# A change to a kernel

A Trainium2 kernel in Tile. Each change is traced through the code before it is run; then its result is given, and at the end why.

## The inputs

From the reference program:

~~~python
D_MODEL = 1024
BATCH = 1
SEQ = 256
DEPTH = 2
DEC_BATCH = 1
DEC_SEQ = 1024
PAST_LEN = 512
GRID_W = 64
NORM_EPS = 1e-6
N_EVEN = (DEPTH + 1) // 2
N_ODD = DEPTH // 2
N_MOD = 6
D_FF = 4 * D_MODEL
GDN_HEADS = 4
GDN_DK = 128
GDN_DV = 128
GDN_CHUNK = 64
QKV_CONV_W = 3
GDN_QK_W = GDN_HEADS * GDN_DK
GDN_V_W = GDN_HEADS * GDN_DV
QKV_W = 2 * GDN_QK_W + GDN_V_W
SC_WIDTH = D_MODEL - GDN_V_W
SC_CONV_W = 3
EV_SPLITS = (QKV_W, GDN_V_W, 2 * GDN_HEADS, 2 * GDN_HEADS, SC_WIDTH, SC_WIDTH, SC_WIDTH)
EV_IN = sum(EV_SPLITS)
EV_OUT = GDN_V_W + SC_WIDTH
ATT_HEADS = 8
ATT_KV_HEADS = 2
ATT_GROUP = ATT_HEADS // ATT_KV_HEADS
ATT_HD = 64
ATT_Q_W = ATT_HEADS * ATT_HD
ATT_KV_W = ATT_KV_HEADS * ATT_HD
WINDOW = 128
ATT_BLOCK = 128
ROPE_BASE = 10000.0
NEG_INF = -1e30
RWKV_HEADS = 8
RWKV_HD = 64
RWKV_W = RWKV_HEADS * RWKV_HD
W_LORA = 64
A_LORA = 64
G_LORA = 128
GN_EPS = 64e-5
RWKV_SPLITS = (RWKV_W, RWKV_W, RWKV_W, 2 * W_LORA, 2 * A_LORA, G_LORA)
F32 = jnp.float32
~~~

The reference program's inputs, by name, type and shape:

~~~text
x_prompt: float32 [1, 256, 1024]
x_sample: float32 [1, 1024, 1024]
state_gdn_fwd: float32 [1, 1, 4, 128, 128]
state_gdn_bwd: float32 [1, 1, 4, 128, 128]
cache_attn_k: float32 [1, 1, 2, 512, 64]
cache_attn_v: float32 [1, 1, 2, 512, 64]
state_rwkv_fwd: float32 [1, 1, 8, 64, 64]
state_rwkv_bwd: float32 [1, 1, 8, 64, 64]
c: float32 [1, 1024]
c_ctx: float32 [1024]
mod_w: float32 [2, 1024, 6144]
mod_b: float32 [2, 6144]
norm_mix: float32 [2, 1024]
norm_mlp: float32 [2, 1024]
mlp_w1: float32 [2, 1024, 4096]
mlp_w2: float32 [2, 4096, 1024]
norm_final: float32 [1024]
ev_w_in: float32 [1, 1024, 3600]
ev_w_out: float32 [1, 1024, 1024]
gdn_conv: float32 [1, 3, 1536]
gdn_a_log: float32 [1, 2, 4]
gdn_dt_bias: float32 [1, 2, 4]
gdn_norm: float32 [1, 128]
sc_conv: float32 [1, 3, 512]
od_w_in: float32 [1, 1024, 2688]
od_w_out: float32 [1, 1024, 1024]
attn_sink: float32 [1, 8]
rwkv_mu: float32 [1, 2, 1920]
rwkv_w0: float32 [1, 2, 512]
rwkv_w_up: float32 [1, 2, 64, 512]
rwkv_a0: float32 [1, 2, 512]
rwkv_a_up: float32 [1, 2, 64, 512]
rwkv_g_up: float32 [1, 128, 512]
rwkv_k_k: float32 [1, 512]
rwkv_k_a: float32 [1, 512]
rwkv_r_k: float32 [1, 8, 64]
rwkv_ln_w: float32 [1, 512]
rwkv_ln_b: float32 [1, 512]
~~~

## The kernel

This version passes the check below. Parts that the changes do not touch are left out, as marked.

~~~python
import math
from contextlib import ExitStack
import numpy as np
import concourse.bass as bass
import concourse.tile as tile
from concourse import mybir
from concourse._compat import with_exitstack
F32 = mybir.dt.float32
F32R = mybir.dt.float32r
BF16 = mybir.dt.bfloat16
AF = mybir.ActivationFunctionType
ALU = mybir.AluOpType
PSUM = bass.MemoryType.PSUM
DRAM = bass.MemoryType.DRAM
P = 128
# ... lines 16 to 24 left out
def const_arrays():
# ... lines 26 to 28 left out
    c128 = {
        "ident": (r == c),
        "ones": np.ones((P, P)),
        "gt": (r > c),
        "lt": (r < c),
# ... lines 34 to 66 left out
def extra_arrays():
    _, a128, _, a64 = const_arrays()
    return {"c128": a128, "c64": a64, "cgm": gram_masks().reshape(P, -1), "crope": rope_tables().reshape(P, -1)}
@with_exitstack
def tile_kernel(ctx, tc, I, O):
    nc = tc.nc
    V, A, G, PE, SY = nc.vector, nc.scalar, nc.gpsimd, nc.tensor, nc.sync
# ... lines 74 to 83 left out
    def ps_t(nm):
        return state[nm].tile([P, 512], F32, tag=nm, name=nm)
# ... lines 86 to 89 left out
    def new_h(es):
        hpool = pool(es, "hpool", 2 * KB, side="right")
        return [(hpool.tile([P, T], F32R, tag="h", name="hhi"), hpool.tile([P, T], F32R, tag="h", name="hlo"))
                for _ in range(KB)]
    def new_x(es):
        xp_ = pool(es, "xpool", KB, side="right")
        return [xp_.tile([P, T], F32, tag="x", name="x") for _ in range(KB)]
    x_dram = dram.tile([KB, P, T], F32, name="x_dram")
    def spill_x(xt, after=None):
# ... lines 99 to 111 left out
    cnames, _, cnames64, _ = const_arrays()
# ... lines 113 to 116 left out
    C = {n: cst[:, k, :] for k, n in enumerate(cnames)}
    C.update({n: cst64[:, k, :] for k, n in enumerate(cnames64)})
    ident = C["ident"]
    def transpose(out, in_):
        PE.transpose(out, in_, ident)
# ... lines 122 to 145 left out
    def load_vec(gi, eng, pl):
# ... lines 147 to 154 left out
        ps = ps_m()
        PE.transpose(ps[:, :n], rows[:n, :], ident[:n, :n])
        V.tensor_copy(out=vt, in_=ps[:, :n])
# ... lines 158 to 169 left out
    def burst(calls, size):
        for i, (f, us) in enumerate(calls):
# ... lines 172 to 179 left out
    def chain(bi, us):
        grant["sum"] = grant.get("sum", 0.0) + us * grant["ratio"]
        if grant["sum"] >= grant["burst"]:
            mark(bi, grant.pop("sum"))
    def run_of(calls, us):
        last = None
        for f in calls:
            if last is None:
                bi = f()
            else:
                with tc.high_priority():
                    bi = f()
                behind(bi, last)
            chain(bi, us)
            last = bi
    def paced(bi, us):
# ... lines 196 to 199 left out
        tc.add_manual_dep(bi.ins, pace["marks"][pace["i"]][0],
                          mybir.DependencyInfo(mybir.DependencyClass.NoSync, mybir.DependencyReason.DATA),
                          reason="behind the chain")
# ... lines 203 to 206 left out
    def split(hi, lo, src, eng_hi=None, eng_lo=None):
        if (eng_hi or "a") == "a":
            A.activation(out=hi, in_=src, func=AF.Copy)
        else:
            V.tensor_copy(out=hi, in_=src)
        if (eng_lo or "g") == "g":
            G.tensor_tensor(out=lo, in0=src, in1=hi.bitcast(F32), op=ALU.subtract)
# ... lines 214 to 227 left out
    def dense_mm(ps, hl, hs, t0, N, order=range(KB)):
        for n, kb in enumerate(order):
            hi, lo = hs[kb]
            wh, wl = hl[:, 0, kb, :], hl[:, 1, kb, :]
            for i, (w, x) in enumerate(((wh, hi), (wh, lo), (wl, hi))):
                paced(PE.matmul(ps[:, :N], w, x[:, t0:t0 + N], start=(n + i == 0), stop=(n == KB - 1 and i == 2)),
                      N / 2400)
    def share(ps, hl, k0, hs, t0, N):
        for kb in range(4):
            hi, lo = hs[kb]
            wh, wl = hl[:, 0, k0 + kb, :], hl[:, 1, k0 + kb, :]
            for i, (w, x) in enumerate(((wh, hi), (wh, lo), (wl, hi))):
# ... lines 240 to 242 left out
    def conditions():
        load_vec(1, A, const)
        V.memset(scp, 0.0)
        for s, nm in enumerate(("c_ctx", "c")):
            th = cvec[:, s, :]
            A.activation(out=th, in_=vec[nm], func=AF.Tanh, scale=0.5)
# ... lines 249 to 251 left out
    def mod_set(wp, l, u):
        ps = ps_t("pm")
# ... lines 254 to 264 left out
        for b in range(4):
            PE.transpose(ps2[:, 64 * b:64 * b + 64], sb[:64, b * P:(b + 1) * P], ident[:64, :64])
# ... lines 267 to 284 left out
    def mod_vec(wp, ring, bank, l, c0, n, on_v, loads=None):
        acc = wp.tile([P, 2, n], F32, tag="acc", name="acc", bufs=1)
        for kb in range(KB):
            src = I["mod_w"][l, kb * P:(kb + 1) * P, c0:c0 + n]
            if on_v:
                w = state[ring].tile([P, n], F32, tag=ring, name="modw")
                SY.dma_start(out=w, in_=src)
                for s in range(2):
                    if kb == 0:
                        bi = V.tensor_scalar(out=acc[:, s], in0=w, scalar1=scp[:, kb, s:s + 1], scalar2=None, op0=ALU.mult)
                    else:
                        bi = V.scalar_tensor_tensor(out=acc[:, s], in0=w, scalar=scp[:, kb, s:s + 1], in1=acc[:, s],
# ... lines 297 to 299 left out
            else:
                w, ahead = next(loads)
                dst = w if kb else acc
                for s in (1, 0):
                    bi = A.activation(out=dst[:, s], in_=w[:, 0], func=AF.Copy, scale=scp[:, kb, s:s + 1])
                    if s and ahead is not None:
                        late(bi, ahead)
                if kb:
                    G.tensor_tensor(out=acc, in0=acc, in1=w, op=ALU.add)
# ... lines 309 to 316 left out
        ps = ps_t(bank)[:, :2 * m]
# ... lines 318 to 322 left out
        V.tensor_tensor(out=mods[l][:, j:j + m, :], in0=ps.rearrange("p (j s) -> p j s", s=2),
                        in1=vec["mod_b"][:, l * 48 + j:l * 48 + j + m].rearrange("p (j o) -> p j o", o=1).to_broadcast([P, m, 2]),
                        op=ALU.add)
    def sum32(pl):
        t = state["sum32"] = pl.tile([P, 32], F32, name="sum32", bufs=1)
        V.tensor_tensor(out=t, in0=ident[:, 0:32], in1=ident[:, 32:64], op=ALU.add)
        for a in (64, 96):
            V.tensor_tensor(out=t, in0=t, in1=ident[:, a:a + 32], op=ALU.add)
# ... lines 331 to 343 left out
    def pow_mhalf(out, in_):
        n = in_.free_size() if hasattr(in_, "free_size") else None
        G.tensor_tensor(out=out, in0=in_, in1=mhalf.to_broadcast(list(in_.shape)), op=ALU.pow)
    def t512():
        return state["t5"].tile([P, 512], F32, tag="t5", name="t5")
    def rstd_chunk(xt, hs, t0, N):
        nt = N // P
        with tc.high_priority():
            pst = ps_t("pn")
            acc = None
            for kb in range(KB):
                sq = state["sq"].tile([P, 512], F32, tag="sq", name="sq")[:, :N]
                A.activation(out=sq, in_=xt[kb][:, t0:t0 + N], func=AF.Square)
                if acc is not None:
                    (G if kb in (2, 5) else V).tensor_tensor(out=sq, in0=sq, in1=acc, op=ALU.add)
# ... lines 359 to 367 left out
    def norm(xt, hs, ab, sh):
        rss = [rstd_chunk(xt, hs, *CHUNKS[0][:2])]
        for ci, (t0, N, s) in enumerate(CHUNKS):
# ... lines 371 to 375 left out
            with tc.high_priority():
                for t in range(nt):
                    PE.matmul(pb[:, t * P:(t + 1) * P], rs[:, t:t + 1].to_broadcast([P, P]), ident,
# ... lines 379 to 391 left out
    def load_x(xp_, xt, chunks):
        for c0 in chunks:
# ... lines 394 to 397 left out
            for kb in range(0, KB, 2):
# ... lines 399 to 402 left out
                for k in range(2):
                    dst, src_ = xt[kb + k][:, c0 * P:c0 * P + 256], ps[:, 256 * k:256 * k + 256]
                    if k:
                        A.activation(out=dst, in_=src_, func=AF.Copy)
                    else:
                        V.tensor_copy(out=dst, in_=src_)
    def mlp(es, l, xt, hs, gate, side=()):
# ... lines 410 to 416 left out
        for g in range(FF // 256):
# ... lines 418 to 452 left out
            for _ in todo:
                pass
        es.close()
    def final(xt, hs):
        with ExitStack() as es:
            np_ = pool(es, "finp", 2)
            gb = np_.tile([P, D], F32, name="gfin", bufs=1)
            SY.dma_start(out=gb, in_=I["norm_final"].rearrange("(o d) -> o d", o=1).to_broadcast([P, D]))
# ... lines 461 to 477 left out
    def raw_tile(pool, name="raw", bufs=1):
        raw = pool.tile([P, T + 4], F32, tag="raw", name=name, bufs=bufs)
        G.memset(raw[:, 0:1], 0.0)
        G.memset(raw[:, TP + 1:TP + 3], 0.0)
        G.memset(raw[:, T + 3:T + 4], 0.0)
# ... lines 483 to 488 left out
    def conv_block(pool, hs, hl, out, w0, w1, w2, raw_bufs=1):
        raw = raw_tile(pool, bufs=raw_bufs)
        for t0, N, s in CHUNKS:
# ... lines 492 to 494 left out
            A.activation(out=raw[:, o:o + N], in_=ps[:, :N], func=AF.Copy)
            A.activation(out=out[:, t0:t0 + N], in_=ps[:, :N], func=AF.Copy, scale=w1)
        conv_side_taps(out, raw, w0, w2)
    mid = {}
    def even_mixer(hs):
# ... lines 500 to 504 left out
        mid.update(o=sp_o, s=sp_s)
# ... lines 506 to 508 left out
        with ExitStack() as es:
# ... lines 510 to 516 left out
            V.tensor_copy(out=identb, in_=ident)
            neg = []
            for d, nm in enumerate(("gt", "lt")):
# ... lines 520 to 525 left out
            def qkv(h, i):
# ... lines 527 to 530 left out
                for t0, N, s in CHUNKS:
                    th = t512()
                    A.activation(out=th[:, :N], in_=dst[:, t0:t0 + N], func=AF.Tanh, scale=0.5)
# ... lines 534 to 537 left out
                if i < 2:
                    ps = ps_t("pm")
                    for t0, N, s in CHUNKS:
# ... lines 541 to 543 left out
                        else:
                            G.tensor_tensor(out=sq[:, :N], in0=dst[:, t0:t0 + N], in1=dst[:, t0:t0 + N], op=ALU.mult)
# ... lines 546 to 553 left out
            def z_gate(j):
                hl = load_w(w_cols(wi, 1536 + j * P))
                zt_ = cp.tile([P, T], F32, tag="cv", name="zg", bufs=2)
                for t0, N, s in CHUNKS:
                    ps = ps_d()
                    dense_mm(ps, hl, hs, t0, N)
                    A.activation(out=zt_[:, t0:t0 + N], in_=ps[:, :N], func=AF.Tanh, scale=0.5)
# ... lines 561 to 565 left out
            def short_conv(j, i):
# ... lines 567 to 570 left out
                for t0, N, s in CHUNKS:
# ... lines 572 to 574 left out
                    if i == 0:
                        A.activation(out=raw[:, o:o + N], in_=ps[:, :N], func=AF.Copy)
# ... lines 577 to 582 left out
                if i == 1:
                    sc = sc_live["sc"] = cp.tile([P, T], F32, tag="cv", name="sc", bufs=2)
                    for t0, n, o in SEGS:
                        A.activation(out=sc[:, t0:t0 + n], in_=raw[:, t0 + o:t0 + o + n], func=AF.Copy, scale=stap(1, j))
# ... lines 587 to 598 left out
            def go_on():
                if next(calls) >= 9:
                    for _ in range(4):
# ... lines 602 to 626 left out
            SY.dma_start(out=alb, in_=I["gdn_a_log"].rearrange("e d h -> e (d h)").to_broadcast([P, 8]))
            SY.dma_start(out=dtb, in_=I["gdn_dt_bias"].rearrange("e d h -> e (d h)").to_broadcast([P, 8]))
            beta = gp.tile([P, NT, 8], F32, name="beta")
            A.activation(out=beta, in_=ba[:, :, 0:8], func=AF.Tanh, scale=0.5)
# ... lines 631 to 634 left out
            V.tensor_tensor(out=ga, in0=ba[:, :, 8:16], in1=dtb.rearrange("p (o c) -> p o c", o=1).to_broadcast([P, NT, 8]),
                            op=ALU.add)
            A.activation(out=gl, in_=ga, func=AF.Abs)
            A.activation(out=gl, in_=gl, func=AF.Exp, scale=-1.0)
            A.activation(out=gl, in_=gl, func=AF.Ln, bias=1.0)
            V.scalar_tensor_tensor(out=ga, in0=ga, scalar=0.0, in1=gl, op0=ALU.max, op1=ALU.add)
            V.scalar_tensor_tensor(out=ga, in0=ga, scalar=-1.0,
                                   in1=alb.rearrange("p (o c) -> p o c", o=1).to_broadcast([P, NT, 8]),
                                   op0=ALU.mult, op1=ALU.mult)
            ps = ps_t("pg")
            for d in range(2):
                gd = ga[:, :, 4 * d:4 * d + 4]
                for k, nm in enumerate((("le", "gt", "ones"), ("ge", "lt", "ones"))[d]):
# ... lines 648 to 661 left out
            bcast = lambda t, n: t.rearrange("p (o q) -> p o q", o=1).to_broadcast([P, n, t.shape[1]])
            def front(h):
# ... lines 664 to 683 left out
                for cs in PAIRS:
                    pair = range(cs.start, cs.stop, cs.step or 1)
                    Dd = []
                    for d in range(2):
                        gm = ge.tile([P, 2, P], F32, tag="gm", name="gm", bufs=1)
                        G.tensor_tensor(out=gm, in0=bcast(C[("le", "ge")[d]], 2),
                                        in1=ga[:, cs, 4 * d + h:4 * d + h + 1].to_broadcast([P, 2, P]), op=ALU.mult)
                        ps = ps_t("pg")
                        pv = ps[:, :256].rearrange("p (c q) -> p c q", q=P)
                        mark(PE.matmul(pv, C[("gt", "lt")[d]], gm, start=True, stop=False), 0.1)
# ... lines 694 to 698 left out
                    for c, ci in enumerate(pair):
# ... lines 700 to 702 left out
                    for c, ci in enumerate(pair):
# ... lines 704 to 710 left out
            def values(h, nk):
# ... lines 712 to 714 left out
                for cs in PAIRS:
                    pair = range(cs.start, cs.stop, cs.step or 1)
                    ps = ps_t("pg")
                    for c, ci in enumerate(pair):
                        mark(PE.transpose(ps[:, c * P:(c + 1) * P], k[:, ci], ident), 0.1)
                        mark(PE.transpose(ps[:, 256 + c * P:256 + (c + 1) * P], v[:, ci], ident), 0.1)
                    V.tensor_copy(out=kt[:, cs], in_=ps[:, :256].rearrange("p (c q) -> p c q", q=P))
                    for c, ci in enumerate(pair):
                        A.activation(out=vt[:, ci, :], in_=ps[:, 256 + c * P:256 + (c + 1) * P], func=AF.Copy,
                                     scale=nk[:, ci:ci + 1])
            def blocks(h):
                sub = ge.tile([80, 32, 32], F32, tag="sub", name="sub")
# ... lines 727 to 734 left out
                SY.dma_start(out=sub, in_=bo.rearrange("d q c j i -> (d q c) j i"))
                for kk in range(30, 0, -1):
                    nj, ni = kk, 31 - kk
                    js, is_ = slice(0, kk), slice(kk + 1, 32)
                    tmp = ge.tile([80, 256], F32, tag="gm", name="stmp", bufs=1)
                    tv = tmp[:, :nj * ni].rearrange("p (j i) -> p j i", i=ni)
                    V.tensor_tensor(out=tv, in0=sub[:, js, kk:kk + 1].to_broadcast([80, nj, ni]),
                                    in1=sub[:, kk:kk + 1, is_].to_broadcast([80, nj, ni]), op=ALU.mult)
                    V.tensor_tensor(out=sub[:, js, is_], in0=sub[:, js, is_], in1=tv, op=ALU.add)
                V.memset(sub.rearrange("p j i -> p (j i)")[:, 0:1024:33], 1.0)
                SY.dma_start(out=bi.rearrange("d q c j i -> (d q c) j i"), in_=sub)
                return bi
            def inverse(bi):
# ... lines 748 to 754 left out
                for d in range(2):
# ... lines 756 to 760 left out
                    for c0 in (0, 5):
# ... lines 762 to 776 left out
                        for b in (0, 64):
                            r = slice(b + 32 * d, b + 32 * d + 32)
                            A.activation(out=U[d][r, cs, b + i0:b + i0 + 32], func=AF.Copy,
                                         in_=psu[r, :320].rearrange("p (c i) -> p c i", i=64)[:, :, i0:i0 + 32])
                        G.memset(t64[o + 32 * d:o + 32 * d + 32, cs, i0:i0 + 32], 0.0)
# ... lines 782 to 784 left out
                for c0 in (0, 5):
# ... lines 786 to 791 left out
                    A.activation(out=zt, in_=psz[:, :320].rearrange("p (c i) -> p c i", i=64), func=AF.Copy)
# ... lines 793 to 796 left out
                    A.activation(out=U[0][0:64, c0:c0 + 5, 64:128], in_=psu[0:64, :320].rearrange("p (c i) -> p c i", i=64),
                                 func=AF.Copy)
                    A.activation(out=U[1][64:128, c0:c0 + 5, 0:64], in_=psu[64:128, :320].rearrange("p (c i) -> p c i", i=64),
                                 func=AF.Copy)
            def recur(h, br2, brd):
# ... lines 802 to 804 left out
                for s in range(2):
                    for d in range(2):
                        st = sm.tile([P, P], F32, tag=f"S{s}{d}", name=f"S{s}{d}", bufs=1)
                        if s == 0:
                            G.memset(st, 0.0)
# ... lines 810 to 813 left out
                def gstep(s, d, ci):
# ... lines 815 to 826 left out
                    A.activation(out=f, in_=p2, func=AF.Copy, scale=br2[:, d, ci:ci + 1])
# ... lines 828 to 832 left out
                    if ci not in seen:
                        seen.add(ci)
                        A.activation(out=ot[:, ci, :], in_=p1[:, P:2 * P], func=AF.Copy, scale=ex[:, d, 0, ci, h:h + 1])
# ... lines 836 to 848 left out
            def tail(h, ot, rq):
# ... lines 850 to 859 left out
                for c0 in range(0, NT, 2):
# ... lines 861 to 863 left out
                    for c in range(2):
                        if c:
                            A.activation(out=ot[:, c0 + c], in_=ot[:, c0 + c], func=AF.Copy, scale=so[:, c0 + c:c0 + c + 1])
# ... lines 867 to 870 left out
                    for c in range(2):
                        mark(PE.transpose(ps[:, c * P:(c + 1) * P], ot[:, c0 + c, :], ident), 0.3)
# ... lines 873 to 924 left out
            for _ in steps:
# ... lines 926 to 949 left out
    def odd_mixer(xt, hs, hes, xes, wes):
# ... lines 951 to 973 left out
        mid.update(a=sp_a, w=sp_w, e=sp_e)
        mid_tap = const.tile([P, 15], F32, name="mid_tap")
        V.tensor_tensor(out=mid_tap, in0=vec["mu"][:, 0:15], in1=vec["mu"][:, 15:30], op=ALU.add)
        V.tensor_scalar(out=mid_tap, in0=mid_tap, scalar1=-1.0, scalar2=1.0, op0=ALU.mult, op1=ALU.add)
        def rkv_j(b, w_):
            return (4 + b, b, 8 + b)[w_]
        def rkv_post(pl, b, w_, raw, bank):
            j = rkv_j(b, w_)
            for t0, N, s in CHUNKS:
# ... lines 983 to 985 left out
                A.activation(out=dst, in_=raw[:, o:o + N], func=AF.Copy, scale=mid_tap[:, j:j + 1])
# ... lines 987 to 991 left out
                else:
# ... lines 993 to 995 left out
                    for c in range(n):
                        paced(PE.transpose(ps[:, c * P:(c + 1) * P], dst[:, c * P:(c + 1) * P], ident), 0.13)
                    tm = pl.tile([P, 4, P], F32, tag="kk", name="tm", bufs=2)
                    A.activation(out=tm[:, :n], in_=ps[:, :N].rearrange("p (c q) -> p c q", q=P), func=AF.Copy)
                    SY.dma_start(out=sp_t[b, t0 // P:t0 // P + n].rearrange("c p q -> p c q"), in_=tm[:, :n])
                if w_ == 0:
                    kk = pl.tile([P, 512], F32, tag="kk", name="kk", bufs=2)[:, :N]
                    A.activation(out=kk, in_=dst, func=AF.Copy, scale=vec["k_k"][:, b:b + 1])
                    sq = pl.tile([P, 512], F32, tag="sq", name="sq", bufs=1)[:, :N]
                    G.tensor_tensor(out=sq, in0=kk, in1=kk, op=ALU.mult)
# ... lines 1006 to 1016 left out
                    for c in range(n):
                        for h in range(2):
                            paced(PE.matmul(ps[64 * h:64 * h + 64, c * P:(c + 1) * P],
                                            rn2[:, c, h:h + 1].to_broadcast([P, 64]), ident, start=True, stop=True), 0.15)
                    V.tensor_tensor(out=kk, in0=kk, in1=ps[:, :N], op=ALU.mult)
                    SY.dma_start(out=sp_r[b][:, 2, sl], in_=kk)
        with ExitStack() as es:
# ... lines 1024 to 1027 left out
            def rotate(t, c0, N):
                tmp = oq.tile([P, 512], F32, tag="rot", name="rot", bufs=2)
                V.stream_shuffle(out=tmp[:, :N], in_=t[:, :N], mask=SHUF)
                G.tensor_tensor(out=tmp[:, :N], in0=tmp[:, :N], in1=rope[:, 1, c0:c0 + N], op=ALU.mult)
                V.tensor_tensor(out=t[:, :N], in0=t[:, :N], in1=rope[:, 0, c0:c0 + N], op=ALU.mult)
                V.tensor_tensor(out=t[:, :N], in0=t[:, :N], in1=tmp[:, :N], op=ALU.add)
            def spill_split(t, dst, t0, N):
# ... lines 1035 to 1037 left out
                for i, x in enumerate((hi, lo)):
# ... lines 1039 to 1053 left out
            for j in (12, 13, 14):
# ... lines 1055 to 1058 left out
                if j == 12:
                    A.activation(out=dst, in_=dst, func=AF.Tanh)
                elif j == 14:
                    A.activation(out=dst, in_=dst, func=AF.Tanh, scale=0.5)
# ... lines 1063 to 1069 left out
            for w_ in range(3):
                hl = load_w(w_cols(wi, 768 + rkv_j(0, w_) * P))
                raw = raw_tile(op, bufs=2)
                for t0, N, s in CHUNKS:
# ... lines 1074 to 1076 left out
                    A.activation(out=raw[:, o:o + N], in_=ps[:, :N], func=AF.Copy)
# ... lines 1078 to 1090 left out
            A.activation(out=ck, in_=ps, func=AF.Copy)
# ... lines 1092 to 1094 left out
            for t0, N, s in CHUNKS:
# ... lines 1096 to 1098 left out
                A.activation(out=kf[:, :N], in_=ps[:, :N], func=AF.Copy)
# ... lines 1100 to 1105 left out
            for t0, N, s in CHUNKS:
# ... lines 1107 to 1109 left out
                A.activation(out=vf[:, :N], in_=ps[:, :N], func=AF.Copy)
# ... lines 1111 to 1114 left out
            for g in range(4):
                hl = load_w(w_q(g))
                for t0, N, s in CHUNKS:
# ... lines 1118 to 1120 left out
                    A.activation(out=qf[:, :N], in_=ps[:, :N], func=AF.Copy, scale=0.125)
# ... lines 1122 to 1126 left out
        def dense_items(b):
# ... lines 1128 to 1130 left out
            def part(t0, N, s, k0):
                def f():
                    if k0 == 0:
                        st["ps"] = [ps_t("pa"), ps_t("pa"), ps_t("po")]
                    for kb in range(k0, k0 + KB // 2):
                        x = state["hst"].tile([P, 2, 512], F32R, tag="hst", name="hst")
                        A.dma_start(out=x[:, :, :N].bitcast(F32), in_=sp_h[kb, :, :, t0:t0 + N])
                        burst([(lambda w_=w_, i=i, w=w, h=h: PE.matmul(
                            st["ps"][w_][:, :N], st["w"][w_][:, w, kb, :], x[:, h, :N],
                            start=(kb + i == 0), stop=(kb == KB - 1 and i == 2)), N / 2400)
                            for w_ in range(3) for i, (w, h) in enumerate(((0, 0), (0, 1), (1, 0)))], 9)
                    if k0:
                        o = t0 + (3 if s else 1)
                        for w_ in range(3):
                            A.activation(out=st["raw"][w_][:, o:o + N], in_=st["ps"][w_][:, :N], func=AF.Copy)
# ... lines 1146 to 1149 left out
            def raws():
                st["raw"] = [raw_tile(state["dn"], bufs=3) for _ in range(3)]
# ... lines 1152 to 1155 left out
        set_ps(pc=1, pp=2, pi=1, pa=3, po=1)
        with ExitStack() as es:
# ... lines 1158 to 1178 left out
            for u, (b, d) in enumerate(units):
# ... lines 1180 to 1196 left out
                if u == 7:
                    pre, last = finish(b)
                    slot = [f for k, f in enumerate(slot) for f in ([f, pre.pop(0)] if k % 4 == 3 and pre else [f])] + pre
                    pace["used"] = max(pace["used"], start)
                k0 = len(slot) // 3
                for k, f in enumerate(slot):
# ... lines 1203 to 1213 left out
    def operands(rin, b, d, sp_r, sp_l):
        ups = None
        if d == 0:
            ups = rin.tile([P, 3, P], F32, tag="ups", name="ups", bufs=2)
            cb = slice(b * P, (b + 1) * P)
            SY.dma_start(out=ups[:, 0], in_=I["rwkv_w_up"].rearrange("e d r c -> (e d r) c")[:, cb])
            for x in range(2):
                SY.dma_start(out=ups[64 - 64 * x:128 - 64 * x, 1], in_=I["rwkv_a_up"][0, x, :, cb])
            SY.dma_start(out=ups[:, 2], in_=I["rwkv_g_up"][0][:, cb])
        def group(c0):
# ... lines 1224 to 1226 left out
            lin = rin.tile([P, 256], F32, tag="lin", name="lin", bufs=2)
            SY.dma_start(out=lin, in_=sp_l[d][:, sl])
            return rkk, lin
        return ups, group, {4: group(4)} if (b, d) == (0, 0) else {}
    def attention(es, sp_q, sp_k, sp_c, vtok_dram):
        ap = pool(es, "att", 1)
        identb = ap.tile([P, P], BF16, name="identb")
        V.tensor_copy(out=identb, in_=ident)
        mk = {}
        for nm in ("gt", "lt"):
# ... lines 1237 to 1241 left out
        SY.dma_start(out=sink, in_=I["attn_sink"].to_broadcast([P, 8]))
        V.tensor_scalar(out=nsink.rearrange("p (g s) -> p s g", s=2), in0=sink.rearrange("p (s g) -> p s g", s=2),
                        scalar1=-1.0, scalar2=None, op0=ALU.mult)
# ... lines 1245 to 1265 left out
        def scores(tq, g, s, ctx_keys, nloc, masks):
            def f():
# ... lines 1268 to 1289 left out
                for n_, (i, m) in enumerate(masks):
# ... lines 1291 to 1299 left out
                for i, (ps, n) in enumerate(parts):
# ... lines 1301 to 1305 left out
        def values(tq, g, s, ctx_keys, nloc):
            def f():
# ... lines 1308 to 1312 left out
                for n in ([4] if ctx_keys else []) + [nloc]:
                    ps = ps_t("pa")
                    for c in range(n):
                        paced(PE.transpose(ps[:, c * P:(c + 1) * P], p[:, c0 + c, :], ident), 0.13)
                    A.activation(out=pT[:, c0:c0 + n, :], in_=ps[:, :n * P].rearrange("p (c k) -> p c k", k=P), func=AF.Copy)
                    c0 += n
                probs[s] = pT
                if s == 0:
                    return
                n = 4 * ctx_keys + nloc
                for i in range(n):
                    for x in range(2):
                        d = slice(64 * x, 64 * x + 64)
                        vv = cvt[:, i, d] if ctx_keys and i < 4 else vS[:, i - 4 * ctx_keys, d]
                        paced(PE.matmul(po[d, g * P:(g + 1) * P], vv, probs[x][:, i, :], start=(i == 0), stop=(i == n - 1)),
                              0.15)
                del ctx_state[tq, g]
            return f
        def end(tq, ctx_keys):
            def f():
                kS, vS, po, nm, sm = ctx_state.pop(tq)
                ex = ap.tile([P, 8], F32, tag="ex", name="ex", bufs=2)
                V.tensor_tensor(out=ex, in0=nm, in1=nsink, op=ALU.subtract)
                A.activation(out=ex, in_=ex, func=AF.Exp)
                for i in range(1 + ctx_keys):
                    V.tensor_tensor(out=ex, in0=ex, in1=sm[:, i], op=ALU.add)
                V.reciprocal(out=ex, in_=ex)
                bc = ps_t("pa")
                for hh in range(8):
                    s, g = hh % 2, hh // 2
                    PE.matmul(bc[64 * s:64 * s + 64, g * P:(g + 1) * P], ex[:, hh:hh + 1].to_broadcast([P, 64]), ident,
                              start=True, stop=True)
                ob = ap.tile([P, 4, P], F32, tag="ob", name="ob", bufs=1)
                A.activation(out=ob, in_=bc.rearrange("p (g t) -> p g t", g=4), func=AF.Copy)
                V.tensor_tensor(out=ob, in0=ob, in1=po.rearrange("p (g t) -> p g t", g=4), op=ALU.mult)
                SY.dma_start(out=mid["a"][:, :, tq * P:(tq + 1) * P].rearrange("g p t -> p g t"), in_=ob)
            return f
        items = []
        for n in range(8):
            lo, hi = max(0, n - 1), min(7, n + 1)
            masks = ([(0, "gt")] if n > 0 else []) + ([(hi - lo, "lt")] if n < 7 else [])
            args = (2 + lo, hi - lo + 1)
            items.append((2 + n, 1, *args, masks))
        items += [(n, 0, 0, 2, []) for n in range(2)]
        first, second = [], []
        for tq, ck, k0, nloc, masks in items:
            fs = [scores(tq, g, s, ck, nloc, masks) for g in range(4) for s in range(2)]
            vs = [values(tq, g, s, ck, nloc) for g in range(4) for s in range(2)]
            b, e = begin(tq, k0, nloc), end(tq, ck)
            first += [lambda b=b, f=fs[0]: (b(), f())] + fs[1:]
            second += vs[:-1] + [lambda e=e, f=vs[-1]: (f(), e())]
        return first[:1] + [x for pair in zip(first[1:], second) for x in pair] + second[-1:]
    def rwkv(es, rin, unit0, sp_r, sp_v, sp_t, sp_l, sp_g, sp_k2):
        rc = pool(es, "rconst", 1)
        gp = pool(es, "rgrp", 8)
        state["more"], turn = None, [0]
        tp = pool(es, "rtmp", 1)
        sp = pool(es, "rsm", 2)
        gmask = rc.tile([P, 2, P], F32, name="gmask")
        SY.dma_start(out=gmask, in_=I["cgm"].rearrange("p (d q) -> p d q", d=2))
        smask = rc.tile([P, 256], F32, name="smask")
        G.memset(smask, 1.0)
        G.memset(smask[:, 0:256:64], 0.0)
        i64 = rc.tile([P, 64], F32, name="i64")
        for x in range(2):
            V.tensor_copy(out=i64[64 * x:64 * x + 64], in_=ident[64 * x:64 * x + 64, 64 * x:64 * x + 64])
        hv = rc.tile([P, 2, 8], F32, name="hv")
        V.tensor_scalar(out=hv[:, 0], in0=vec["w0"], scalar1=0.5, scalar2=None, op0=ALU.mult)
        V.tensor_scalar(out=hv[:, 1], in0=vec["a0"], scalar1=0.5, scalar2=None, op0=ALU.mult)
        kah = rc.tile([P, 2, 4], F32, name="kah")
        V.tensor_scalar(out=kah[:, 0], in0=vec["k_a"], scalar1=0.5, scalar2=None, op0=ALU.mult)
        V.tensor_scalar(out=kah[:, 1], in0=vec["k_a"], scalar1=-0.5, scalar2=1.0, op0=ALU.mult, op1=ALU.add)
        hr = [slice(0, 64), slice(64, 128)]
        live = {}
        def prep(b, d):
            ups, group, first = unit0 if (b, d) == (0, 0) else operands(rin, b, d, sp_r, sp_l)
            if d == 0:
                live["ups", b] = ups
            ups = live["ups", b]
            raw = sp.tile([P, 64], F32, tag="sraw", name="sraw", bufs=2)
            SY.dma_start(out=raw, in_=I[("state_rwkv_fwd", "state_rwkv_bwd")[d]][0, 0, 2 * b:2 * b + 2].rearrange(
                "h v k -> (h v) k"))
# ... lines 1395 to 1411 stand in the diff
                cum = tp.tile([P, 256], F32, tag="cum", name="cum", bufs=1)
                sg_ = 1 if d == 0 else -1
                V.tensor_tensor_scan(out=cum[:, ::sg_], data0=smask, data1=lw[:, ::sg_], initial=0.0,
                                     op0=ALU.mult, op1=ALU.add)
                px = tp.tile([P, 4, 65], F32, tag="px", name="px", bufs=1)
                G.memset(px[:, :, 64 * d:64 * d + 1], 1.0)
                cv = cum.rearrange("p (c q) -> p c q", q=64)
                A.activation(out=px[:, :, 1 - d:65 - d], in_=cv, func=AF.Exp)
                ip = tp.tile([P, 4, 64], F32, tag="ip", name="ip", bufs=1)
                A.activation(out=ip, in_=cv, func=AF.Exp, scale=-1.0)
                V.tensor_copy(out=pc[:, c0:c0 + 4], in_=px[:, :, 64 - 64 * d])
                k2 = tp.tile([P, 4, 64], F32, tag="k2", name="k2", bufs=2)
                t3 = th.rearrange("p (c q) -> p c q", q=64)
                V.tensor_scalar(out=k2, in0=t3, scalar1=kah[:, 0, b:b + 1], scalar2=kah[:, 1, b:b + 1],
                                op0=ALU.mult, op1=ALU.add)
                G.tensor_tensor(out=k2, in0=k2, in1=k, op=ALU.mult)
                SY.dma_start(out=sp_k2[b % 2, d][:, sl], in_=k2.rearrange("p c q -> p (c q)"))
                V.scalar_tensor_tensor(out=t3, in0=t3, scalar=1.0, in1=kk, op0=ALU.add, op1=ALU.mult)
                if state["more"]:
                    turn[0] += 1
                g = state["more"] if state["more"] and turn[0] % 10 in (9, 0) else gp
                AR = g.tile([P, 4, 2, 64], F32, tag="AR", name="AR")
                BK = tp.tile([P, 4, 3, 64], F32, tag="BK", name="BK", bufs=2)
                G.tensor_tensor(out=AR[:, :, 1], in0=kk, in1=px[:, :, d:d + 64], op=ALU.mult)
                V.tensor_tensor(out=AR[:, :, 0], in0=r, in1=px[:, :, 1 - d:65 - d], op=ALU.mult)
                V.tensor_tensor(out=BK[:, :, 0], in0=k2, in1=ip, op=ALU.mult)
# ... lines 1438 to 1456 stand in the diff
            blk = lambda Gm, qd: Gm[32 * qd:32 * qd + 32, :, 1 - qd // 2, 128 + 32 * (qd % 2):160 + 32 * (qd % 2)]
            for c0 in order:
                for qd in range(4):
                    SY.dma_start(out=bo[qd, c0:c0 + 4].rearrange("c j i -> j c i"), in_=blk(grp[c0][1], qd))
            sub = sp.tile([80, 32, 32], F32, tag="sub", name="sub", bufs=1)
            SY.dma_start(out=sub, in_=bo.rearrange("q c j i -> (q c) j i"))
            for k_ in (range(30, 0, -1) if d == 0 else range(1, 31)):
                js = slice(0, k_) if d == 0 else slice(k_ + 1, 32)
                is_ = slice(k_ + 1, 32) if d == 0 else slice(0, k_)
                nj, ni = (k_, 31 - k_) if d == 0 else (31 - k_, k_)
                tmp = sp.tile([80, 240], F32, tag="stmp", name="stmp", bufs=1)
# ... lines 1468 to 1476 stand in the diff
                    SY.dma_start(out=blk(grp[c0][1], qd), in_=bi[qd, c0:c0 + 4].rearrange("c j i -> j c i"))
            return order, grp, pc
        def recur(b, d, unit):
            order, grp, pc = unit
            mz = C[f"mz{d}"].rearrange("p (o q) -> p o q", o=1).to_broadcast([P, 4, 64])
            SH = {}
            for s in range(2):
                SH[s] = tp.tile([P, 4, 64], F32, tag="SH", name="SH", bufs=4)
                if s == 0:
                    G.memset(SH[s][:, 0], 0.0)
                else:
                    raw = live.pop(("raw", b, d))
                    ps = ps_t("pi")
                    for h in range(2):
                        PE.matmul(ps[hr[h], :64], raw[hr[h], :], ident[hr[h], hr[h]], start=True, stop=True)
                    V.tensor_copy(out=SH[s][:, 0], in_=ps[:, :64])
            work, fins = {}, []
            X = [(hr[1 - h], h) for h in range(2)]
            def stage_values(c0):
                AR, Gm = grp[c0]
                VS = tp.tile([P, 4, 2, 64], F32, tag="VS", name="VS", bufs=3)
                for h in range(2):
                    SY.dma_start(out=VS[hr[h], :, h, :],
                                 in_=sp_t[b, c0 // 2:c0 // 2 + 2, :, hr[h]].rearrange("c (e t) v -> t (c e) v", e=2))
                ps = ps_t("pi")
                for c in range(4):
                    for o, h in X:
                        chain(PE.matmul(ps[o, P * c:P * c + 64], AR[hr[h], c, 1], ident[hr[h], hr[h]],
                                        start=True, stop=True), 0.09)
                    for o, h in X:
                        chain(PE.matmul(ps[o, P * c + 64:P * c + P], Gm[hr[h], c, h, 128:], VS[hr[h], c, h, :],
                                        start=True, stop=True), 0.09)
                AG = tp.tile([P, 4, P], F32, tag="AG", name="AG", bufs=2)
                A.activation(out=AG, in_=ps.rearrange("p (c q) -> p c q", c=4), func=AF.Copy)
                work[c0] = [VS, AG]
            def stage_inverse(c0):
                AR, Gm = grp[c0]
                t64 = sp.tile([P, 4, 64], F32, tag="t64", name="t64", bufs=1)
                for o, h in X:
                    V.transpose(out=t64[o].rearrange("p c i -> p (c i)"), in_=Gm[o, :, h, 128:])
                ps = ps_t("pi")
                for c in range(4):
                    for o, h in X:
                        chain(PE.matmul(ps[o, 64 * c:64 * c + 64], Gm[o, c, h, 128:], t64[o, c, :], start=True, stop=True), 0.09)
                zt = sp.tile([P, 4, 64], F32, tag="zt", name="zt", bufs=1)
                V.tensor_tensor(out=zt, in0=ps[:, :256].rearrange("p (c i) -> p c i", i=64), in1=mz, op=ALU.mult)
                for c in range(4):
                    for o, h in X:
                        chain(PE.matmul(ps[o, 256 + 64 * c:320 + 64 * c], zt[o, c, :], Gm[o, c, h, 128:],
                                        start=True, stop=True), 0.09)
                for o, h in X:
                    q = slice(o.start + 32 * d, o.start + 32 * d + 32)
                    i0 = 32 - 32 * d
                    src = ps[q, 256:].rearrange("p (c i) -> p c i", i=64)[:, :, i0:i0 + 32]
                    if h:
                        A.activation(out=Gm[q, :, h, 128 + i0:160 + i0], in_=src, func=AF.Copy)
                    else:
                        V.tensor_copy(out=Gm[q, :, h, 128 + i0:160 + i0], in_=src)
            def stage_solve(c0):
                AR, Gm = grp[c0]
                VS, AG = work[c0]
                ps = ps_t("pi")
                for c in range(4):
                    for o, h in X:
                        chain(PE.matmul(ps[o, P * c:P * c + P], Gm[o, c, h, 128:], AG[o, c, :], start=True, stop=True), 0.15)
                wu = ps.rearrange("p (c q) -> p c q", c=4)
                W = tp.tile([P, 4, 64], F32, tag="W", name="W", bufs=2)
                A.activation(out=W, in_=wu[:, :, 0:64], func=AF.Copy)
                V.tensor_copy(out=VS[hr[1], :, 0, :], in_=wu[hr[1], :, 64:])
                A.activation(out=VS[hr[0], :, 1, :], in_=wu[hr[0], :, 64:], func=AF.Copy)
                work[c0].append(W)
            def stage_maps(c0):
                AR, Gm = grp[c0]
                VS, AG, W = work[c0]
                ps = ps_t("pi")
                for c in range(4):
                    for o, h in X:
                        chain(PE.matmul(ps[hr[h], P * c:P * c + P], W[o, c, :], Gm[o, c, h, 0:128], start=True, stop=True), 0.15)
                mr = ps.rearrange("p (c q) -> p c q", c=4)
                M = tp.tile([P, 4, 64], F32, tag="M", name="M", bufs=2)
                V.tensor_tensor(out=M, in0=mr[:, :, 0:64], in1=i64.rearrange("p (o q) -> p o q", o=1).to_broadcast([P, 4, 64]),
                                op=ALU.add)
                V.tensor_tensor(out=AR[:, :, 0], in0=mr[:, :, 64:], in1=AR[:, :, 0], op=ALU.add)
                work[c0].append(M)
            def stage_chain(c0):
                AR, Gm = grp[c0]
# ... lines 1563 to 1570 left out
                for c in range(4):
                    for h in range(2):
                        chain(PE.matmul(pk[hr[h], 64 * c:64 * c + 64], Gm[:, c, h, 0:64], VS[:, c, h, :], start=True, stop=True), 0.09)
                K = tp.tile([P, 4, 64], F32, tag="K", name="K", bufs=2)
                V.tensor_tensor(out=K, in0=pk[:, :256].rearrange("p (c q) -> p c q", c=4),
                                in1=pc[:, c0:c0 + 4].rearrange("p (c o) -> p c o", o=1).to_broadcast([P, 4, 64]), op=ALU.mult)
                for n, c in enumerate(cs):
                    if n == 3 and last and s:
                        break
                    for h in range(2):
                        chain(PE.matmul(pk[hr[h], 256 + 64 * c:320 + 64 * c], M[hr[h], c, :], S[hr[h], n, :], start=True, stop=True), 0.09)
# ... lines 1582 to 1593 left out
                for n, c in enumerate(cs):
                    for h in range(2):
                        mm = PE.matmul(py[hr[h], 64 * c:64 * c + 64], Gm[:, c, h, 64:128], VS[:, c, h, :],
# ... lines 1597 to 1601 left out
                        chain(mm, 0.06)
                for n, c in enumerate(cs):
                    for h in range(2):
                        chain(PE.matmul(py[hr[h], 64 * c:64 * c + 64], AR[hr[h], c, 0], S[hr[h], n, :],
                                        start=False, stop=True, skip_group_check=True), 0.06)
                y = py[:, :256].rearrange("p (c q) -> p c q", c=4)
                if d == 0:
                    yt = live["Y", b, c0 // 4] = tp.tile([P, 4, 64], F32, tag="Yt", name="Yt", bufs=8)
                    A.activation(out=yt, in_=y, func=AF.Copy)
# ... lines 1611 to 1616 left out
            for n, c0 in enumerate(order):
# ... lines 1618 to 1627 left out
            for h in range(2):
                PE.matmul(ps[hr[h], :64], fin[hr[h]], ident[hr[h], hr[h]], start=True, stop=True)
# ... lines 1630 to 1632 left out
        def finish(b):
            ups = live.pop(("ups", b))
            bcol = lambda t: t.rearrange("p (c o) -> p c o", o=1).to_broadcast([P, 4, 64])
            def loads(c0):
                sl = slice(64 * c0, 64 * c0 + 256)
                vg = state["ends"].tile([P, 5, 256], F32, tag="vg", name="vg")
                for i, src in enumerate((sp_r[b][:, 0, sl], sp_k2[b % 2, 0][:, sl], sp_k2[b % 2, 1][:, sl], sp_v[b][:, sl],
# ... lines 1640 to 1648 left out
            def bonus(vg):
                G.tensor_tensor(out=vg[:, 1], in0=vg[:, 1], in1=vg[:, 2], op=ALU.add)
                V.scalar_tensor_tensor(out=vg[:, 1], in0=vg[:, 1], scalar=vec["r_k"][:, b:b + 1], in1=vg[:, 0],
                                       op0=ALU.mult, op1=ALU.mult)
            def head_norm(Yt, y2):
# ... lines 1654 to 1656 left out
                G.tensor_tensor(out=Yt, in0=Yt, in1=bcol(mean), op=ALU.add)
# ... lines 1658 to 1664 left out
                G.tensor_tensor(out=Yt, in0=Yt, in1=bcol(rst), op=ALU.mult)
            def by_feature(ps, Yt):
                for c in range(4):
                    for h in range(2):
                        PE.matmul(ps[hr[h], 64 * c:64 * c + 64], Yt[hr[h], c, :], ident[hr[h], hr[h]],
                                  start=True, stop=True)
            def affine(yT, ps):
                A.activation(out=yT, in_=ps[:, :256], func=AF.Identity, scale=vec["ln_w"][:, b:b + 1],
                             bias=vec["ln_b"][:, b:b + 1])
            def part(k):
# ... lines 1675 to 1686 left out
                PE.matmul(pg[:, :256], ups[:, 2, :], vg[:, 4], start=True, stop=True)
                G.tensor_tensor(out=yT, in0=yT, in1=vg[:, 3], op=ALU.add)
# ... lines 1689 to 1691 left out
            def ahead(k):
# ... lines 1693 to 1697 left out
                paced(PE.matmul(ps[:, :256], ups[:, 2, :], vg[:, 4], start=True, stop=True), 0.5)
                V.tensor_tensor(out=vg[:, 0], in0=vg[:, 3], in1=ps[:, 256:], op=ALU.mult)
                A.activation(out=vg[:, 1], in_=ps[:, :256], func=AF.Copy)
                SY.dma_start(out=mid["e"][:, :, 64 * c0:64 * c0 + 256], in_=vg[:, 0:2])
            def rest(c0):
# ... lines 1703 to 1705 left out
                pl, shape = {"rkk": (rin, [P, 3, 256]), "BK": (tp, [P, 4, 3, 64]), "vg": (state["ends"], [P, 5, 256])}[tg]
                eg = pl.tile(shape, F32, tag=tg, name="eg", bufs=2)
                if tg == "BK":
# ... lines 1709 to 1714 left out
                G.tensor_tensor(out=eg[:, 2], in0=eg[:, 2], in1=eg[:, 0], op=ALU.add)
                V.tensor_tensor(out=eg[:, 2], in0=eg[:, 2], in1=eg[:, 1], op=ALU.mult)
                SY.dma_start(out=mid["w"][b][:, sl], in_=eg[:, 2])
            EG = ("rkk", "rkk", "BK", "BK", "vg")
# ... lines 1719 to 1809 left out
def kernel(**inputs):
# ... lines 1811 to 1813 left out
    arrays, I, O = {}, {}, []
# ... lines 1815 to 1818 left out
        I[name] = nc.dram_tensor(f"in_{name}_dram", a.shape, mybir.dt.from_np(a.dtype),
                                 kind="ExternalInput").ap()
    for i, shape in enumerate(_OUTS):
# ... lines 1822 to 1826 left out
~~~

## The check

Each version is built for the chip and then run in the instruction-level simulator with its race detector on. The run must end, and the outputs must be finite and agree with the reference within bounds. A version can fail by a data race, a semaphore race, a deadlock, NaN or inf, wrong values, a read of memory that it has not written, or a refusal by the build. The simulator fills memory that was never written with NaN and refuses most reads of bytes that still belong to an earlier tile. Tile gives a tile its slot at its first write; tiles of one tag take their slots in the order in which the code first writes them, while other ready work may be reordered; a deadlock over slots is found when the kernel is built. The race detector takes semaphore waits and drains, with what follows from them, as order. Queue order serves between TensorE's matmuls and transposes, except in the row-tile case below; on another engine it does not order a compute instruction's write after an earlier compute instruction's read, whatever the distance. It also counts as data races, when nothing orders them, two engines on one PSUM bank and 32-partition quadrant, reads included; two matmuls from different row tiles of one tiling mode into one bank and quadrant; and two Pool instructions in which different Q7 cores both read or both write the same 16 partitions, the cores being counted from each operand's start partition. A wait on an engine's compute instruction covers its earlier compute instructions. Most reads of SBUF or PSUM bytes last written under another tensor's name are refused, padding included.

## Change 1, to the kernel above

~~~diff
--- before.py
+++ after.py
@@ -1395,17 +1395,24 @@
             live["raw", b, d] = raw
             pc = sp.tile([P, NC], F32, tag="pc", name="pc", bufs=3)
             order = [4, 0, 8, 12, 16] if d == 0 else [16, 0, 12, 8, 4]
+            paired = 2 * b + d >= 3
             grp = {}
             for c0 in order:
                 t0, sl = 64 * c0, slice(64 * c0, 64 * c0 + 256)
                 rkk, lin = first.pop(c0, None) or group(c0)
                 r, k, kk = (rkk[:, i].rearrange("p (c q) -> p c q", q=64) for i in range(3))
-                pss = [ps_t("pp"), ps_t("pp")]
                 lt = tp.tile([P, 2, 256], F32, tag="lt", name="lt", bufs=2)
-                run_of([lambda i=i, q=q: PE.matmul(pss[i][:, :256], ups[q, i, :], lin[q, :], start=True, stop=True)
-                        for i, q in enumerate((hr[d], hr[1 - d]))], 0.22)
+                low = lambda i, q: PE.matmul(pss[i], ups[q, i, :], lin[q, :], start=True, stop=True)
+                if paired:
+                    pss = [ps_t("pp")[:, :256] for _ in range(2)]
+                    run_of([lambda i=i, q=q: low(i, q) for i, q in enumerate((hr[d], hr[1 - d]))], 0.22)
+                else:
+                    ps = ps_t("pp")
+                    pss = [ps[:, :256], ps[:, 256:]]
+                    for i, q in enumerate((hr[d], hr[1 - d])):
+                        chain(low(i, q), 0.43)
                 for i in range(2):
-                    A.activation(out=lt[:, i], in_=pss[i][:, :256], func=AF.Tanh, scale=0.5,
+                    A.activation(out=lt[:, i], in_=pss[i], func=AF.Tanh, scale=0.5,
                                  bias=hv[:, i, 4 * d + b:4 * d + b + 1])
                 lw, th = lt[:, 0], lt[:, 1]
                 G.tensor_scalar(out=lw, in0=lw, scalar1=C1, scalar2=C1, op0=ALU.mult, op1=ALU.add)
@@ -1438,19 +1445,34 @@
                 V.scalar_tensor_tensor(out=BK[:, :, 1], in0=t3, scalar=-0.5, in1=ip, op0=ALU.mult, op1=ALU.mult)
                 G.tensor_tensor(out=BK[:, :, 2], in0=k2, in1=ip, op=ALU.mult)
                 Gm = g.tile([P, 4, 2, 192], F32, tag="Gm", name="Gm")
-                both = lambda c, h: BK[hr[h], c, h:h + 2, :].rearrange("p a q -> p (a q)")
-                pss = [ps_t("pp"), ps_t("pp")]
-                run_of([lambda c=c, h=h: PE.transpose(pss[h][:, 64 * c:64 * c + 64], both(c, h), ident[hr[h], hr[h]])
-                        for c in range(4) for h in (1, 0)], 0.07)
-                for h in (1, 0):
-                    A.activation(out=Gm[:, :, h, 0:64], in_=pss[h][:, :256].rearrange("p (c k) -> p c k", c=4), func=AF.Copy)
-                psg = [ps_t("pp"), ps_t("pp")]
-                run_of([lambda c=c, h=h: PE.matmul(psg[h][:, P * c:P * c + P], both(c, h),
-                                                   AR[hr[h], c].rearrange("p a q -> p (a q)"), start=True, stop=True)
-                        for c in range(4) for h in (1, 0)], 0.11)
-                for h in (1, 0):
-                    V.tensor_tensor(out=Gm[:, :, h, 64:], in0=psg[h].rearrange("p (c q) -> p c q", c=4),
-                                    in1=gmask[:, d:d + 1].to_broadcast([P, 4, P]), op=ALU.mult)
+                if paired:
+                    both = lambda c, h: BK[hr[h], c, h:h + 2, :].rearrange("p a q -> p (a q)")
+                    pss = [ps_t("pp"), ps_t("pp")]
+                    run_of([lambda c=c, h=h: PE.transpose(pss[h][:, 64 * c:64 * c + 64], both(c, h), ident[hr[h], hr[h]])
+                            for c in range(4) for h in (1, 0)], 0.07)
+                    for h in (1, 0):
+                        A.activation(out=Gm[:, :, h, 0:64], in_=pss[h][:, :256].rearrange("p (c k) -> p c k", c=4), func=AF.Copy)
+                    psg = [ps_t("pp"), ps_t("pp")]
+                    run_of([lambda c=c, h=h: PE.matmul(psg[h][:, P * c:P * c + P], both(c, h),
+                                                       AR[hr[h], c].rearrange("p a q -> p (a q)"), start=True, stop=True)
+                            for c in range(4) for h in (1, 0)], 0.11)
+                    for h in (1, 0):
+                        V.tensor_tensor(out=Gm[:, :, h, 64:], in0=psg[h].rearrange("p (c q) -> p c q", c=4),
+                                        in1=gmask[:, d:d + 1].to_broadcast([P, 4, P]), op=ALU.mult)
+                else:
+                    for h in range(2):
+                        ps = ps_t("pp")
+                        for c in range(4):
+                            chain(PE.matmul(ps[:, P * c:P * c + P], BK[hr[h], c, h:h + 2, :].rearrange("p a q -> p (a q)"),
+                                            AR[hr[h], c].rearrange("p a q -> p (a q)"), start=True, stop=True), 0.22)
+                        V.tensor_tensor(out=Gm[:, :, h, 64:], in0=ps.rearrange("p (c q) -> p c q", c=4),
+                                        in1=gmask[:, d:d + 1].to_broadcast([P, 4, P]), op=ALU.mult)
+                    for h in range(2):
+                        ps = ps_t("pp")
+                        for c in range(4):
+                            chain(PE.transpose(ps[:, 64 * c:64 * c + 64], BK[hr[h], c, h:h + 2, :].rearrange("p a q -> p (a q)"),
+                                               ident[hr[h], hr[h]]), 0.13)
+                        A.activation(out=Gm[:, :, h, 0:64], in_=ps[:, :256].rearrange("p (c k) -> p c k", c=4), func=AF.Copy)
                 grp[c0] = (AR, Gm)
             bo = dram.tile([4, NC, 32, 32], F32, name=f"rbo{b}{d}")
             bi = dram.tile([4, NC, 32, 32], F32, name=f"rbi{b}{d}")
@@ -1468,9 +1490,9 @@
                 tv = tmp[:, :nj * ni].rearrange("p (j i) -> p j i", i=ni)
                 in0 = sub[:, js, k_:k_ + 1].to_broadcast([80, nj, ni])
                 in1 = sub[:, k_:k_ + 1, is_].to_broadcast([80, nj, ni])
-                G.tensor_tensor(out=tv, in0=in0, in1=in1, op=ALU.mult)
-                G.tensor_tensor(out=sub[:, js, is_], in0=sub[:, js, is_], in1=tv, op=ALU.add)
-            G.memset(sub.rearrange("p j i -> p (j i)")[:, 0:1024:33], 1.0)
+                V.tensor_tensor(out=tv, in0=in0, in1=in1, op=ALU.mult)
+                V.tensor_tensor(out=sub[:, js, is_], in0=sub[:, js, is_], in1=tv, op=ALU.add)
+            V.memset(sub.rearrange("p j i -> p (j i)")[:, 0:1024:33], 1.0)
             SY.dma_start(out=bi.rearrange("q c j i -> (q c) j i"), in_=sub)
             for c0 in order:
                 for qd in range(4):
~~~

### Trace

1. The diff, hunk by hunk.
- Hunk 1: adds `paired = 2 * b + d >= 3`. The paired path keeps two `ps_t("pp")` tiles and `run_of`. The unpaired path takes one "pp" tile, splits it into `ps[:, :256]` and `ps[:, 256:]`, and issues the two low-rank matmuls through `chain`. The Tanh activations now read `pss[i]`.
- Hunk 2: the paired path is the old code. The unpaired path takes one "pp" tile per head for four Gram matmuls, masked into `Gm[:, :, h, 64:]` on VectorE. It then takes one "pp" tile per head for four transposes, copied into `Gm[:, :, h, 0:64]` on ScalarE.
- Hunk 3: the elimination loop on `sub` and `tmp`, and the diagonal `memset`, move from GpSimd to VectorE.

2. Which units take the new path? `2 * b + d` is 0 for (0,0), 1 for (0,1), 2 for (1,0), 3 for (1,1) and 7 for (3,1). The first three units are unpaired and the other five are paired. The lines that list `units` are left out, but `prep` names `(b, d) == (0, 0)` as the unit fed by `unit0`, so the unpaired branch is traced. Each unpaired unit runs five groups, `[4, 0, 8, 12, 16]` for d = 0 and `[16, 0, 12, 8, 4]` for d = 1, which gives 15 trips of the new code.

3. Does `low` see the right `pss`? The lambda is defined before `pss` is assigned, but it looks the name up when called. Both branches assign `pss` before the first call in the same trip. The paired output `ps_t("pp")[:, :256]` equals the old `pss[i][:, :256]`, so that path is unchanged.

4. Where do the two unpaired matmuls write? `ps_t` returns `[P, 512]` F32, which is 2048 bytes per partition, one bank. Take unit (0,0), c0 = 4.
- i = 0, q = `hr[0]`: operands `ups[0:64, 0, :]` and `lin[0:64, :]` start at partition 0 with K = 64. `ups` is `[P, 3, P]`, so the stationary operand has 128 columns and the output covers partitions 0 to 127, bytes 0 to 1023.
- i = 1, q = `hr[1]`: operands `ups[64:128, 1, :]` and `lin[64:128, :]` start at partition 64. The output covers partitions 0 to 127, bytes 1024 to 2047 of the same bank.

The Trainium skill, "TensorE: Matmul & The Clock Gate", states that the row of the tile position follows the partition at which the operands start in SBUF. These are therefore row tiles 0 and 64 of one tiling mode, 64 rows by 128 columns. For unit (0,1) the order is row 64 and then row 0. Both matmuls write all four quadrants of one bank on every trip, through c0 = 16 of unit (1,0).

5. Does anything order those two matmuls? The loop is `chain(low(i, q), 0.43)`. `chain` adds to `grant["sum"]` and may call `mark(bi, ...)`, and it prints no wait. The bodies of `mark` and `behind` are left out; the printed manual edge in `paced` is of class `NoSync`. The second matmul reads nothing that the first writes, and the column ranges are disjoint. No instruction of another engine stands between them, since both activations are written after the loop. Tile gives two TensorE instructions queue order only, and the check excludes queue order across row tiles. The Trainium skill, "PSUM — Partial Sum Buffer", states that different row tiles may not use one bank at the same time, that software must synchronise them, and that this pairing on one bank and quadrant raised the collision error when measured. The removed line `pss = [ps_t("pp"), ps_t("pp")]` gave each row tile a live tile and so a bank of its own. That protection is gone on this path, and this is a PSUM bank conflict between two matmuls.

6. Would the values be wrong apart from the conflict? Each matmul has `start=True, stop=True`. The second clears the written-bits of the bank but leaves the data in columns 0 to 255, and nothing accumulates there afterwards. The activation for i reads `pss[i]` with the unchanged bias `hv[:, i, 4 * d + b]`. ScalarE reading a bank that TensorE writes is a pair of two engines within one tensor, which Tile serialises. The arithmetic stands.

7. Hunk 2, Gram matmuls: is one bank shared by row tiles? For h = 0, a fresh `ps` receives c = 0 to 3 at columns 0, 128, 256 and 384, ending at 512. All four read `BK[hr[0]]` and `AR[hr[0]]`, row tile 0. For h = 1 another `ps_t("pp")` receives four matmuls from row tile 64. Within a tile there is a single row tile. If a later tile reuses a bank, its first write waits for the release of the earlier tile, which follows the VectorE or ScalarE read, which itself waited on the matmuls. The operand expressions equal `both(c, h)` and the old moving operand, and the VectorE multiply has one PSUM input and `gmask` in SBUF. This part is closed by the `ps = ps_t("pp")` inside `for h in range(2)`.

8. Hunk 2, transposes. The input is 64 partitions by 128 elements and the output `ps[:, 64 * c:64 * c + 64]` is 128 by 64, so c = 3 ends at column 256, exactly what the activation reads. Again each h has its own tile. Swapping the order of the Gram and transpose blocks matters to the values only if one reads or writes bytes that the other writes. Both read `BK`, and they write disjoint columns of `Gm`, 64 to 191 and 0 to 63. Every byte of `Gm` is written for both heads.

9. Slots of "pp". `set_ps(... pp=2 ...)` gives two. An unpaired trip takes 1 + 2 + 2 = 5 tiles, against six in a paired trip. Each is read to its end by an instruction that needs no later "pp" tile: the first feeds `lt`, which leads to `BK` and `AR`, and it is released after the two activations. No cycle over slots arises here.

10. Hunk 3. `sub` is `[80, 32, 32]` and `tmp` is `[80, 240]`, both in SBUF from partition 0, so the two inputs start in the same quadrant. For d = 0, k_ = 30 gives 30 × 1, k_ = 15 gives 15 × 16 = 240, and k_ = 1 gives 1 × 30; all fit in 240. For d = 1 the factors swap, with the same maximum. `tv` is written by the multiply before the add reads it, and `sub` is loaded by the DMA above the loop. Tile tracks these tile accesses and emits the waits, including the write of `tv` after the earlier read. The memset with step 33 addresses 32 fp32 elements per partition, an element step along the free dimension in SBUF, which VectorE writes. fp32 multiply and add are VectorE operations, and the result is the same.

11. Weighing. Hunks 2 and 3 close. The one fault found is in step 5: row tiles 0 and 64 write one bank and all four quadrants with only queue order between them. It needs no particular schedule, and it is met at the first group of the first unpaired unit. No printed line makes the build refuse, and no printed line adds a semaphore between the pair. The forecast is a data race reported by the detector.

Verdict before the run: it fails with a data race (chance of passing: 8 in 100).

### Result

The version failed with a data race.

~~~text
PsumBankConflict: PSUM bank conflict (core 0): PE WRITE(pp_17811) and the earlier PE WRITE(pp_17811) both use PSUM bank 1, partitions 0-31, and nothing orders them: the earlier instruction is PE instruction #9840 and engine PE is only synchronized with PE instructions through #9839. PSUM collision: two Tensor Engine matmuls from different row tiles (stationary operands at SBUF partitions 0 and 64, tiling mode 64x128) write the same PSUM bank quadrant (partitions 0-127 and 0-127) without ordering. The PE array runs different row tiles of one tiling mode concurrently; on trn2 this is NRT error 1004 (PSUM_COLLISION) at 4 or more fp32 columns per matmul and silently wrong sums at 1-2 columns.
Prior Instruction I-17812 :  PE Matmult wait:S[Activation_49]>=1321 out=[dt.float32@pp_17811_set:[[512, 128], [1, 256]]] in=[dt.float32@lin_17036_set:[[256, 64], [1, 256]], dt.float32@ups_17029_set:[[384, 64], [1, 128]]] start_tensor_calc=True stop_tensor_calc=True tile_size=(64, 128) tile_position=(0, 0)  update:S[PE_49]++1
Current Instruction I-17813 :  PE Matmult wait:S[DMAHW0_49]>=1312 out=[dt.float32@pp_17811_set+256:[[512, 128], [1, 256]]] in=[dt.float32@lin_17036_set+16384:[[256, 64], [1, 256]], dt.float32@ups_17029_set+24704:[[384, 64], [1, 128]]] start_tensor_calc=True stop_tensor_calc=True tile_size=(64, 128) tile_position=(64, 0)  update:S[PE_49]++1
~~~

## Trying a fix

Steps 4 and 5 found this fault: I-17812 at tile_position (0, 0) and I-17813 at (64, 0) are the two `low` matmuls, both writing pp_17811 in bank 1. Each needs its own live "pp" tile; the other unpaired loops already have one per head.

~~~diff
--- before.py
+++ after.py
@@ -1408,6 +1408,5 @@
                     run_of([lambda i=i, q=q: low(i, q) for i, q in enumerate((hr[d], hr[1 - d]))], 0.22)
                 else:
-                    ps = ps_t("pp")
-                    pss = [ps[:, :256], ps[:, 256:]]
+                    pss = [ps_t("pp")[:, :256] for _ in range(2)]
                     for i, q in enumerate((hr[d], hr[1 - d])):
                         chain(low(i, q), 0.43)
~~~

Two live tiles never share a bank, so row tiles 0 and 64 now write different banks, and a reused bank waits for its reader. An unpaired trip takes six "pp" tiles instead of five, over the same two slots; each activation frees its slot without needing a later tile. PSUM stays at 1 + 2 + 1 + 3 + 1 = 8 banks. The remaining risk is a later fault that this early stop hid, perhaps through the left-out pacing code. Chance of passing: 90 in 100.

The patched version passed the check.

The run confirms that separate "pp" tiles for the two `low` matmuls clear the conflict, and that six tiles per unpaired trip build over two slots; the patched version was not run on a chip. This is a cure: each row tile has a bank of its own. Only the sharing of one bank by the two low-rank outputs is given up. The Gram, transpose and VectorE hunks passed together, none tested alone. The other unpaired tiles each serve one row tile, so no other printed line of the change needs mending.

## Why change 1 failed

The deciding rule, stated by the message and by the Trainium skill, "PSUM — Partial Sum Buffer": different row tiles of one tiling mode may not write one bank and quadrant unsynchronised, and disjoint columns do not help. Before the change, `pss = [ps_t("pp"), ps_t("pp")]` protected these lines.

A chip would likely be harmed too (not run): message and page agree on error 1004 from 4 fp32 columns per matmul, and these write 256.

The trace in hindsight. The first forecast, of a data race, was right, and so was the fix's. Step 5 decided it, on the tile positions and bank arithmetic of step 4, and both hold. Step 5 rested on the left-out body of `mark`; the message settles that nothing ordered the second matmul after the first. Steps 2 and 11 rested on the left-out `units`; the message shows row 0 first, hence a trip with d = 0, but does not name the unit or group.

The patched version keeps the Gram, transpose and VectorE changes, and its pass bears out steps 7, 8 and 10 for the simulator. Step 9 counted five "pp" tiles in an unpaired trip; the failing version got past the build, where a deadlock over slots is found, which bears that step out. The patched version takes six and built as well.

To carry over. When a change makes several matmuls write one PSUM tile, as merging two tiles into column halves does here, check the start partitions of the operands of each matmul that writes it. If they differ, as 0 and 64 do here, the matmuls are different row tiles, and in one tiling mode queue order does not keep them apart in a bank and 32-partition quadrant that both write.
